# A change to a kernel

A Trainium2 kernel in Tile. Each change is traced through the code before it is run; then its result is given, and at the end why.

## The inputs

From the reference program:

~~~python
D_MODEL = 1024
BATCH = 1
SEQ = 256
DEPTH = 2
GRID_W = 64
CTX_LEN = 256
HEAD_DIM = 128
N_Q_HEADS = 8
N_KV_HEADS = 2
Q_PER_KV = N_Q_HEADS // N_KV_HEADS
ATTN_WIDTH = N_Q_HEADS * HEAD_DIM
KV_WIDTH = N_KV_HEADS * HEAD_DIM
WINDOW = 128
BLOCK = 128
BAND = BLOCK + 2 * WINDOW
N_FREQ = HEAD_DIM // 4
ROPE_BASE = 10000.0
D_RNN = D_MODEL
N_RNN_BLOCKS = 8
RNN_BLOCK_W = D_RNN // N_RNN_BLOCKS
CONV_W = 4
CONV_LEFT = 2
LRU_C = 8.0
N_BRANCH = 2
D_FF = ((8 * D_MODEL + 3 * 256 - 1) // (3 * 256)) * 256
IN_SIZES = (D_RNN, D_RNN, ATTN_WIDTH, KV_WIDTH, KV_WIDTH, N_BRANCH * D_MODEL)
IN_WIDTH = sum(IN_SIZES)
MOD_CHUNKS = 6
EPS = 1e-6
NEG_INF = -1e30
kernel_name = 'hybrid_rglru_swa_diffusion_block'
_drawn_inputs = setup_inputs
def setup_inputs(seed: int = 0) -> dict:
    key = jax.random.key(seed)
    ks = jax.random.split(key, 24)
    f32 = jnp.float32
    def nrm(k, shape, scale):
        return jax.random.normal(k, shape, f32) * scale
    L = DEPTH
    a0 = jax.random.uniform(ks[15], (L, 2, D_RNN), f32, 0.9, 0.999)
    return {
        'x': nrm(ks[0], (BATCH, SEQ, D_MODEL), 1.0),
        'c': nrm(ks[1], (BATCH, D_MODEL), 1.0),
        'ctx': nrm(ks[2], (BATCH, CTX_LEN, D_MODEL), 1.0),
        'c_ctx': nrm(ks[3], (D_MODEL,), 1.0),
        'w_mod': nrm(ks[4], (L, D_MODEL, MOD_CHUNKS * D_MODEL), 0.5 * D_MODEL ** -0.5),
        'b_mod': nrm(ks[5], (L, MOD_CHUNKS * D_MODEL), 0.02),
        'g_mix_pre': 1.0 + nrm(ks[6], (L, D_MODEL), 0.02),
        'g_mix_post': 1.0 + nrm(ks[7], (L, D_MODEL), 0.02),
        'g_ffn_pre': 1.0 + nrm(ks[8], (L, D_MODEL), 0.02),
        'g_ffn_post': 1.0 + nrm(ks[9], (L, D_MODEL), 0.02),
        'w_in': nrm(ks[10], (L, D_MODEL, IN_WIDTH), D_MODEL ** -0.5),
        'conv_w': nrm(ks[11], (L, CONV_W, D_RNN), CONV_W ** -0.5),
        'conv_b': nrm(ks[12], (L, D_RNN), 0.02),
        'lru_wa': nrm(ks[13], (L, 2, N_RNN_BLOCKS, RNN_BLOCK_W, RNN_BLOCK_W), RNN_BLOCK_W ** -0.5),
        'lru_ba': nrm(ks[14], (L, 2, D_RNN), 0.02),
        'lru_wx': nrm(ks[16], (L, 2, N_RNN_BLOCKS, RNN_BLOCK_W, RNN_BLOCK_W), RNN_BLOCK_W ** -0.5),
        'lru_bx': nrm(ks[17], (L, 2, D_RNN), 0.02),
        'lru_lam': jnp.log(a0) - jnp.log1p(-a0),
        'attn_sink': nrm(ks[18], (L, N_Q_HEADS), 0.5),
        'w_o_rnn': nrm(ks[19], (L, D_RNN, D_MODEL), D_RNN ** -0.5),
        'w_o_attn': nrm(ks[20], (L, ATTN_WIDTH, D_MODEL), ATTN_WIDTH ** -0.5),
        'w_out': nrm(ks[21], (L, D_MODEL, D_MODEL), D_MODEL ** -0.5),
        'w_ffn_in': nrm(ks[22], (L, D_MODEL, 2 * D_FF), D_MODEL ** -0.5),
        'w_ffn_out': nrm(ks[23], (L, D_FF, D_MODEL), D_FF ** -0.5),
    }
def setup_inputs(seed=0):
    import zlib
    import numpy as np
    out = dict(_drawn_inputs(seed))
    spreads = {}
    factors = {'g_mix_pre': 5.113,
     'g_mix_post': 6.603,
     'g_ffn_pre': 5.045,
     'g_ffn_post': 6.941,
     'lru_ba': 8.0,
     'lru_bx': 8.0,
     'attn_sink': 8.0}
    for name, (base, spread) in spreads.items():
        noise = np.random.default_rng([zlib.crc32(name.encode()), seed]).standard_normal(out[name].shape)
        drawn = base * np.exp(spread * noise) if base else spread * noise
        out[name] = jnp.asarray(drawn.astype(out[name].dtype))
    for name, factor in factors.items():
        out[name] = (out[name] * factor).astype(out[name].dtype)
    return out
~~~

## The kernel

This version passes the check below. Parts that the changes do not touch are left out, as marked.

~~~python
import math
from contextlib import ExitStack
import concourse.bass as bass
import concourse.tile as tile
from concourse import mybir
from concourse._compat import with_exitstack
F32 = mybir.dt.float32
F32R = mybir.dt.float32r
BF16 = mybir.dt.bfloat16
AF = mybir.ActivationFunctionType
ALU = mybir.AluOpType
AX = mybir.AxisListType
PSUM = bass.MemoryType.PSUM
P = 128
D = 1024
KD = 8
S = 256
T = 512
L = 2
NH = 8
NKV = 2
HD = 128
FF = 2816
NF = FF // P
GRID_W = 64
SCALE = HD ** -0.5
EPS = 1e-6
FF_PARTS = ((0, 6), (6, 14), (14, 22))
VEC = {}
# ... lines 30 to 41 left out
NVEC = _off
XR, GR, Q, K_, V_, GA, GB = 0, 8, 16, 24, 26, 28, 36
def layer_units(l):
    def col(sa, a, sb, b):
        return ("col", l, sa, a, sb, b)
# ... lines 47 to 78 left out
def unit_width(u):
    if u[0] == "lru":
        return 1024
    if u[0] == "row":
        return u[4] * 512
    return 2048
UNITS = layer_units(0) + layer_units(1)
MOD_CHUNKS = [(0, 2), (0, 3), (0, 4), (0, 5), (1, 0), (1, 1), (1, 2), (1, 3), (1, 4), (1, 5)]
class Unit:
    def __init__(self, his, los):
        self.his = his
        self.los = los
    def hi(self, off, n):
        s, o = divmod(off, 1024)
        return self.his[s][:, o:o + n]
    def lo(self, off, n):
        s, o = divmod(off, 1024)
        return self.los[s][:, o:o + n]
@with_exitstack
def tile_hybrid_block(ctx: ExitStack, tc: tile.TileContext, xin, wstream, mod_start, mod_stream,
                      vec, g_mix_post, g_ffn_post, b_mod, sink, consts, out):
    nc = tc.nc
    ctx.enter_context(tc.manual_schedule(engines={mybir.EngineType.PE, mybir.EngineType.SP}))
    V, A, G, PE = nc.vector, nc.scalar, nc.gpsimd, nc.tensor
    cst = ctx.enter_context(tc.tile_pool(name="cst", bufs=1))
    wl = ctx.enter_context(tc.tile_pool(name="wl", bufs=3))
    wh = ctx.enter_context(tc.tile_pool(name="wh", bufs=4))
    tp = ctx.enter_context(tc.tile_pool(name="tp", bufs=31))
    up = ctx.enter_context(tc.tile_pool(name="up", bufs=9))
    sm = ctx.enter_context(tc.tile_pool(name="sm", bufs=24))
    pm = ctx.enter_context(tc.tile_pool(name="pm", bufs=4, space=PSUM))
    pa = ctx.enter_context(tc.tile_pool(name="pa", bufs=4, space=PSUM))
    uid = [0]
    def nm(s):
        uid[0] += 1
        return f"{s}{uid[0]}"
    def tt(shape, dt=F32):
        return tp.tile(shape, dt, tag="T", name=nm("t"))
    def pair():
        return tt([P, 2, T], F32R)
    parts = {}
    def piece(key, per, shape, dt):
        t, i = parts.get(key, (None, per))
        if i == per:
            t, i = tt([P, per] + shape, dt), 0
        parts[key] = (t, i + 1)
        return t[:, i]
    def pairn(n, key):
        return pair() if n == T else piece(key, 2, [2, n], F32R)
    def gate_tile(n, key):
        return piece((key, n), 2 * T // n, [n], F32)
    def ut(shape, dt=F32):
        return up.tile(shape, dt, tag="U", name=nm("u"))
    def col(n=1, dt=F32):
        return sm.tile([P, n], dt, tag=f"c{n}", name=nm("c"))
    def mmb():
        return pm.tile([P, T], F32, tag="mm", name=nm("pm"))
    def auxb(shape=(P, T)):
        return pa.tile(list(shape), F32, tag="aux", name=nm("pa"))
    KO = (0, 2, 1, 3, 4, 6, 5, 7)
    def hi_copy(eng, dst, src):
        if eng == "A":
            A.copy(dst, src)
        else:
            V.tensor_copy(dst, src)
    def lo_sub(eng, dst, src, hi):
        (G if eng == "G" else V).tensor_tensor(out=dst, in0=src, in1=hi.bitcast(F32), op=ALU.subtract)
    def split_psum(ps_ap, hi_ap, lo_ap):
        A.copy(hi_ap, ps_ap)
        lo_sub("V", lo_ap, ps_ap, hi_ap)
    def split_sb(src, hi_ap, lo_ap, hi="V", lo="V"):
        hi_copy(hi, hi_ap, src)
        lo_sub(lo, lo_ap, src, hi_ap)
    def mm(o, w, x, start, stop):
        PE.matmul(o, lhsT=w, rhs=x, start=bool(start), stop=bool(stop))
    def mm3(o, ah, al, bh, bl, first, last):
        mm(o, ah, bh, first, False)
        mm(o, ah, bl, False, False)
        mm(o, al, bh, False, last)
# ... lines 158 to 160 left out
    hi_pat = ["A"]
    hi_n = [0]
    def dma_next():
        u = next(dma_units, None)
        if u is None:
            return
        w = unit_width(u)
        raw = wl.tile([P, 2048], F32, tag="wl", name=nm("wl"))
        nc.sync.dma_start(out=raw[:, :w],
                          in_=wstream[woff[0]:woff[0] + P * w].rearrange("(p w) -> p w", p=P))
        woff[0] += P * w
        raws.append((raw, w))
    part_units = []
    def split_half(big=False):
        if not part_units or part_units[-1][3]:
            if not raws:
                return
            raw, w = raws.pop(0)
            part_units.append([raw, w, Unit([], []), False, 0])
        p = part_units[-1]
        raw, w, u, _, s0 = p
        n = min(1024, w - s0)
        if big:
            hi, lo = tt([P, 1024], F32R), tt([P, 1024], F32R)
        else:
            hi = wh.tile([P, 1024], F32R, tag="wh", name=nm("wh"))
            lo = wh.tile([P, 1024], F32R, tag="wlo", name=nm("wlo"))
        hi_copy(hi_pat[0][hi_n[0] % len(hi_pat[0])], hi[:, :n], raw[:, s0:s0 + n])
        lo_sub("V", lo[:, :n], raw[:, s0:s0 + n], hi[:, :n])
        hi_n[0] += 1
        u.his.append(hi)
        u.los.append(lo)
        p[4] = s0 + n
        p[3] = p[4] >= w
    def split_next():
        split_half()
        if part_units and not part_units[-1][3]:
            split_half()
    def unit(presplit=True):
        if not part_units:
            split_half()
        if not part_units[0][3]:
            split_half()
        u = part_units.pop(0)[2]
        dma_next()
        if presplit and not part_units:
            split_next()
        return u
    def proj_into(ps, u, off, src, n0, n1):
        for k in range(KD):
            mm3(ps[:, n0:n1], u.hi(off + k * P, P), u.lo(off + k * P, P),
                src[k][:, 0, n0:n1], src[k][:, 1, n0:n1], k == 0, k == KD - 1)
    def proj_many(targets, src, n0, n1, k0=0, k1=KD):
        for k in range(k0, k1):
            for ps, u, off in targets:
                mm3(ps[:, n0:n1], u.hi(off + k * P, P), u.lo(off + k * P, P),
                    src[k][:, 0, n0:n1], src[k][:, 1, n0:n1], k == 0, k == KD - 1)
    def proj(u, off, src, n0, n1, bank=mmb):
        ps = bank()
        proj_into(ps, u, off, src, n0, n1)
        return ps
    vt = cst.tile([P, NVEC], F32, name="vt")
    nc.sync.dma_start(out=vt, in_=vec)
    ct = cst.tile([P, 1024], F32, name="ct")
    A.dma_start(out=ct, in_=consts)
    sk = cst.tile([P, 2, L * NH], F32, name="sk")
    A.dma_start(out=sk[:, 0, :], in_=sink.partition_broadcast(P))
# ... lines 228 to 231 left out
    negh = cst.tile([P, 1], F32, name="negh")
    G.memset(negh, -0.5)
    def vcol(key, i=0, n=1):
        return vt[:, VEC[key] + i:VEC[key] + i + n]
    def mean_sq(src):
        ss = col()
        junk = ut([P, D], BF16)
        A.activation(out=junk[:, :src.shape[-1]], in_=src, func=AF.Square, scale=D ** -0.5, accum_out=ss)
        return ss
    def rstd_of(s0, s1=None):
        ms = col()
        if s1 is None:
            V.tensor_scalar(out=ms, in0=s0, scalar1=EPS, scalar2=None, op0=ALU.add)
        else:
            V.scalar_tensor_tensor(out=ms, in0=s0, scalar=EPS, in1=s1, op0=ALU.add, op1=ALU.add)
        r = col()
        G.tensor_tensor(out=r, in0=ms, in1=negh, op=ALU.pow)
        return r
    def h_block(h, ft, c0, c1, ps, ab, lo):
        a, b = ab[:, 0, ft:ft + 1], ab[:, 1, ft:ft + 1]
        hi = h[ft][:, 0, c0:c1]
        A.activation(out=hi, in_=ps, func=AF.Identity, scale=a, bias=b)
        h32 = ut([P, S])[:, :c1 - c0]
        V.tensor_scalar(out=h32, in0=ps, scalar1=a, scalar2=b, op0=ALU.mult, op1=ALU.add)
        lo_sub(lo, h[ft][:, 1, c0:c1], h32, hi)
    def x_transposed(xn, ft, ps):
        for i, x in enumerate(xn):
            PE.transpose(ps[:, i * P:(i + 1) * P], x[:, ft * P:(ft + 1) * P], ident)
    sc_ = cst.tile([P, 16], F32, name="silu_c")
    A.activation(out=sc_, in_=vt[:, 0:16], func=AF.Silu)
    cmod = (sc_[:, 0:8], sc_[:, 8:16])
    chi = cst.tile([P, 16], F32R, name="chi")
    V.tensor_copy(chi, sc_)
    clo = cst.tile([P, 16], F32R, name="clo")
    lo_sub("V", clo, sc_, chi)
    st = tt([P, KD, 4, 32], F32R)
    for i, src in enumerate((chi[:, 0:8], chi[:, 8:16], clo[:, 0:8], clo[:, 8:16])):
        V.tensor_copy(st[:, :, i, :], src.unsqueeze(2).to_broadcast([P, KD, 32]))
    ab_t = {}
    def ab_of(key):
        if key not in ab_t:
            ab_t[key] = cst.tile([P, 2, 2, 8], F32, name=f"ab{key[0]}{key[1]}")
        return ab_t[key]
    mod_raw = []
    def start_dma(ft):
        raw = wl.tile([P, 2048], F32, tag="wl", name=nm("wl"))
        nc.sync.dma_start(out=raw, in_=mod_start[ft * P * 2048:(ft + 1) * P * 2048].rearrange("(p w) -> p w", p=P))
        mod_raw.append(raw)
    mod_hl = {}
    def start_split(ft):
        raw = mod_raw.pop(0)
        his, los = [], []
        for i in range(2):
            hi, lo = tt([P, 1024], F32R), tt([P, 1024], F32R)
            hi_copy("A", hi, raw[:, i * 1024:(i + 1) * 1024])
            lo_sub("V" if i == 0 or ft % 2 else "G", lo, raw[:, i * 1024:(i + 1) * 1024], hi)
            his.append(hi)
            los.append(lo)
        mod_hl[ft] = Unit(his, los)
    def start_mod(ft):
        u = mod_hl.pop(ft)
        ps = auxb((P, 2 * P))
        for k in range(KD):
            w = st[:, k].rearrange("p a b -> p (a b)")
            mm(ps, w, u.hi(k * 256, 256), k == 0, False)
            mm(ps, w, u.lo(k * 256, 256), False, k == KD - 1)
        row = ut([P, 2 * P])
        A.copy(row, ps)
        return row
    bsc = cst.tile([P, 8], F32, name="bsc")
    V.tensor_scalar(out=bsc, in0=vcol(("bmod", 0), 8, 8), scalar1=1.0, scalar2=None, op0=ALU.add)
    def start_ab(ft, row):
        ab = ab_of((0, 0))
        ps = auxb((P, 2, 4, 32))
        for ch in range(2):
            PE.transpose(ps[:, ch].rearrange("p a b -> p (a b)"), row[:, ch * P:(ch + 1) * P], ident)
        d = sm.tile([P, 2, 2], F32, tag="d22", name=nm("c"), bufs=3)
        e = sm.tile([P, 2, 2], F32, tag="e22", name=nm("c"), bufs=3)
        V.tensor_copy(e, ps[:, :, 2:4, 0])
        V.tensor_tensor(out=d, in0=ps[:, :, 0:2, 0], in1=e, op=ALU.add)
        V.tensor_scalar(out=ab[:, :, 1, ft], in0=d[:, 0, :], scalar1=vcol(("bmod", 0), ft), scalar2=None, op0=ALU.add)
        V.tensor_scalar(out=ab[:, :, 0, ft], in0=d[:, 1, :], scalar1=bsc[:, ft:ft + 1],
                        scalar2=vcol(("gmp", 0), ft), op0=ALU.add, op1=ALU.mult)
    def kv_step(uk, uv, psk, psv, src, k, halves):
        first, last = k == KO[0], k == KO[-1]
        for n0, n1 in halves:
            if uk:
                for g in range(NKV):
                    mm3(psk[g][:, n0:n1], uk.hi(g * 1024 + k * P, P), uk.lo(g * 1024 + k * P, P),
                        src[k][:, 0, n0:n1], src[k][:, 1, n0:n1], first, last)
            if uv:
                for t in range(n0 // P, n1 // P):
                    tok = slice(t * P, (t + 1) * P)
                    mm3(psv[t // 2][:, t % 2, :], src[k][:, 0, tok], src[k][:, 1, tok],
                        uv.hi(k * 256, 256), uv.lo(k * 256, 256), first and t % 2 == 0, last and t % 2 == 1)
# ... lines 327 to 338 left out
        V.tensor_scalar(out=x_t[t], in0=x_t[t], scalar1=r, scalar2=None, op0=ALU.mult)
    psk = [mmb() for _ in range(NKV)]
    psv = [pm.tile([P, 2, 2 * HD], F32, tag="mm", name=nm("pm")) for _ in range(2)]
    for i in range(KD + 3):
# ... lines 343 to 350 left out
        if i < 2:
            split_next()
        if 1 <= i <= KD:
            ft = i - 1
# ... lines 355 to 365 left out
    dma_next()
    split_next()
    V.tensor_scalar(out=sk[:, 1, :], in0=sk[:, 0, :], scalar1=-1.0, scalar2=None, op0=ALU.mult)
    bfc = cst.tile([P, 3, P], BF16, name="bfc")
# ... lines 370 to 372 left out
    ones_r = cst.tile([P, P], F32R, name="ones_r")
    V.tensor_copy(ones_r, ones)
    lam = vt[:, VEC["lam", 0]:VEC["lam", 0] + 32]
    lt = [cst.tile([P, 32], F32, name=f"lam{i}") for i in range(5)]
    e, z, z2, q_, nsp = lt
    nal = q_
    def softplus_table():
        V.tensor_scalar(out=nal, in0=lam, scalar1=-1.0, scalar2=None, op0=ALU.mult)
        V.tensor_tensor(out=nal, in0=nal, in1=lam, op=ALU.min)
        A.activation(out=e, in_=nal, func=AF.Exp)
        A.activation(out=z, in_=e, func=AF.Ln)
        V.tensor_tensor(out=z, in0=nal, in1=z, op=ALU.subtract)
        V.scalar_tensor_tensor(out=e, in0=z, scalar=1.0, in1=e, op0=ALU.add, op1=ALU.mult)
        V.tensor_scalar(out=z2, in0=e, scalar1=2.0, scalar2=None, op0=ALU.add)
        V.reciprocal(out=z2, in_=z2)
        V.tensor_tensor(out=z, in0=e, in1=z2, op=ALU.mult)
        V.tensor_tensor(out=z2, in0=z, in1=z, op=ALU.mult)
        V.tensor_scalar(out=q_, in0=z2, scalar1=1.0 / 17, scalar2=1.0 / 15, op0=ALU.mult, op1=ALU.add)
        for d in (13, 11, 9, 7, 5, 3, 1):
            V.tensor_tensor(out=q_, in0=q_, in1=z2, op=ALU.mult)
            V.tensor_scalar(out=q_, in0=q_, scalar1=1.0 / d, scalar2=None, op0=ALU.add)
        V.tensor_tensor(out=q_, in0=q_, in1=z, op=ALU.mult)
        V.tensor_scalar(out=z, in0=lam, scalar1=-1.0, scalar2=0.0, op0=ALU.mult, op1=ALU.max)
        V.scalar_tensor_tensor(out=z, in0=q_, scalar=2.0, in1=z, op0=ALU.mult, op1=ALU.add)
        V.tensor_scalar(out=nsp, in0=z, scalar1=-8.0, scalar2=None, op0=ALU.mult)
        V.tensor_scalar(out=e, in0=z, scalar1=4.0, scalar2=None, op0=ALU.mult)
# ... lines 399 to 404 left out
    def mod_dma():
        if mod_i[0] < len(pieces):
            i = mod_i[0]
            mod_i[0] += 1
            raw = tt([P, D])
            nc.sync.dma_start(out=raw, in_=mod_stream[i * P * D:(i + 1) * P * D].rearrange("(p w) -> p w", p=P))
            mod_q.append(raw)
    def mod_gen():
        mod_dma()
        yield
        for l, ch in MOD_CHUNKS:
            nv = 2 if (l == 0 or ch < 2) else 1
            accs = [tt([P, D]) for _ in range(nv)]
            for k in range(KD):
                if (l, ch, k) != (0, 2, 0) and not mod_q:
                    mod_dma()
                raw = mod_q.pop(0)
                mod_dma()
                for s in range(nv):
                    if k == 0:
                        V.tensor_scalar(out=accs[s], in0=raw, scalar1=cmod[s][:, 0:1], scalar2=None, op0=ALU.mult)
                    else:
                        V.scalar_tensor_tensor(out=accs[s], in0=raw, scalar=cmod[s][:, k:k + 1], in1=accs[s],
                                               op0=ALU.mult, op1=ALU.add)
                if k == KD - 1 and ch in (2, 5):
                    gs = []
                    brow = tt([P, D])
                    nc.sync.dma_start(out=brow[0:1, :], in_=b_mod[l:l + 1, ch * D:(ch + 1) * D])
                    for s in range(nv):
                        G.tensor_tensor(out=accs[s][0:1, :], in0=accs[s][0:1, :], in1=brow[0:1, :], op=ALU.add)
                    for s in range(nv):
                        g = tt([P, D])
                        nc.sync.dma_start(out=g, in_=g_post[ch][l].partition_broadcast(P))
                        gs.append(g)
                if k < KD - 1:
                    yield
            pending.append((l, ch, accs, gs if ch in (2, 5) else None))
            yield
    pending = []
    held = []
    HELD = ((1, 3), (1, 4), (1, 5))
    def reduce_mod(l, ch, accs, gs, bank=auxb):
        pss = []
        for s, acc in enumerate(accs):
            if ch in (2, 5):
                for hf in range(2):
                    pss.append(bank())
                    PE.matmul(pss[-1], lhsT=ones, rhs=acc[:, hf * T:(hf + 1) * T], start=True, stop=True)
            else:
                pss.append(bank())
                for ft in range(KD):
                    PE.matmul(pss[-1][:, 2 * ft:2 * ft + 2], lhsT=acc[:, ft * P:(ft + 1) * P], rhs=ones[:, 0:2],
                              start=True, stop=True)
        def finish():
            if ch in (2, 5):
                for i, ps in enumerate(pss):
                    g = gs[i // 2][:, (i % 2) * T:(i % 2 + 1) * T]
                    V.tensor_tensor(out=g, in0=g, in1=ps, op=ALU.mult)
                for s, g in enumerate(gs):
                    gg[l, ch, s] = g
                return
            which, is_sc = divmod(ch, 3)
            ab = ab_of((l, which))
            for s, ps in enumerate(pss):
                dst = ab[:, s, 1 - is_sc, :]
                V.tensor_tensor(out=dst, in0=ps[:, 0:16].rearrange("p (f two) -> p f two", two=2)[:, :, 0],
                                in1=vcol(("bmod", l), ch * 8, 8), op=ALU.add)
                if is_sc:
                    V.scalar_tensor_tensor(out=dst, in0=dst, scalar=1.0,
                                           in1=vcol(("gfp" if which else "gmp", l), 0, 8),
                                           op0=ALU.add, op1=ALU.mult)
        return finish
    mods = mod_gen()
    def tick(n=1):
        while pending:
            p = pending.pop(0)
            if p[:2] in HELD:
                held.append(p)
            else:
                reduce_mod(*p)()
        for _ in range(n):
            if pending:
                break
            next(mods, None)
    for l in range(L):
        need = l < L - 1
        N = T if need else S
        NT = N // P
        HALVES = ((0, S), (S, T))[:N // S]
        def rope(ps, dst, ctx_too):
            qf = ut([P, S])
            qs = ut([P, S])
            V.tensor_tensor(out=qf, in0=ps[:, :S], in1=ropeC, op=ALU.mult)
            for blk in range(4):
                A.copy(qs[blk * 32:blk * 32 + 32, :], ps[(blk ^ 1) * 32:(blk ^ 1) * 32 + 32, :S])
            G.tensor_tensor(out=qs, in0=qs, in1=ropeS, op=ALU.mult)
            if ctx_too:
                split_psum(ps[:, S:T], dst[:, 0, S:T], dst[:, 1, S:T])
            V.tensor_tensor(out=qf, in0=qf, in1=qs, op=ALU.add)
            split_sb(qf, dst[:, 0, :S], dst[:, 1, :S])
# ... lines 505 to 507 left out
        for g in range(NKV):
            rope(psk[g], kT[g], True)
        for t2 in range(2):
            split_psum(psv[t2], vhi[:, 2 * t2:2 * t2 + 2, :], vlo[:, 2 * t2:2 * t2 + 2, :])
        def scores(hd, q):
            k = kT[hd // 4]
            snk = l * NH + hd
            jobs = [(0, 0), (1, 0)] + ([(2, S), (3, S)] if need else [])
            nj = len(jobs)
            pss = []
            mx, ngm, rs, se, rc = (col(4) for _ in range(5))
            for qt, k0 in jobs:
# ... lines 520 to 522 left out
                qc = slice(qt * P, (qt + 1) * P)
                mm(o, q[:, 0, qc], k[:, 0, k0:T], True, False)
                if qt < 2:
                    mo = (1 - qt) * P
                    mm(ps[:, mo:mo + P], bfc[:, 0, :], bfc[:, 1 + qt, :], False, False)
                mm(o, q[:, 0, qc], k[:, 1, k0:T], False, False)
                mm(o, q[:, 1, qc], k[:, 0, k0:T], False, True)
                pss.append(o)
                if qt < 2:
                    V.reduce_max(out=mx[:, qt:qt + 1], in_=o, axis=AX.X)
                elif qt == 3:
                    V.reduce_max(out=mx[:, 2:4], in_=ps.rearrange("p (a b) -> p a b", a=2), axis=AX.X)
            V.tensor_scalar(out=ngm[:, :nj], in0=mx[:, :nj], scalar1=-SCALE, scalar2=sk[:, 1, snk:snk + 1],
                            op0=ALU.mult, op1=ALU.min)
            probs = []
            for qt, k0 in jobs:
                if qt < 3:
                    pt = ut([P, T])
                pr = pt[:, :T] if qt < 2 else pt[:, (qt - 2) * S:(qt - 1) * S]
                A.activation(out=pr, in_=pss[qt], func=AF.Exp, scale=SCALE, bias=ngm[:, qt:qt + 1],
                             accum_out=rs[:, qt:qt + 1])
                probs.append(pr)
            A.activation(out=se[:, :nj], in_=ngm[:, :nj], func=AF.Exp, bias=sk[:, 0, snk:snk + 1])
            def normalise():
                V.tensor_tensor(out=rs[:, :nj], in0=rs[:, :nj], in1=se[:, :nj], op=ALU.add)
                V.reciprocal(out=rc[:, :nj], in_=rs[:, :nj])
                for qt, _ in jobs:
                    V.tensor_scalar(out=probs[qt], in0=probs[qt], scalar1=rc[:, qt:qt + 1], scalar2=None,
                                    op0=ALU.mult)
            return probs, normalise
        def probs_transposed(probs):
            ph = []
            for q0, kt0 in [(0, 0), (0, 2)] + ([(2, 0)] if need else []):
                ps = pm.tile([P, 2, S], F32, tag="mm", name=nm("pm"))
                for k2 in range(2):
                    for q2 in range(2):
                        PE.transpose(ps[:, k2, q2 * P:(q2 + 1) * P],
                                     probs[q0 + q2][:, (kt0 + k2) * P:(kt0 + k2 + 1) * P], ident)
                d = pair()
                split_psum(ps.rearrange("p a b -> p (a b)"), d[:, 0, :], d[:, 1, :])
                ph.append(d)
            return ph
        def weighted_values(hd, ph):
            g = hd // 4
            po = auxb()
            jobs = [(0, [(ph[kt // 2], kt % 2, kt) for kt in range(4)])]
            if need:
                jobs.append((S, [(ph[2], kt, 2 + kt) for kt in range(2)]))
            for o0, ks in jobs:
                for i, (d, k2, kt) in enumerate(ks):
                    vs = slice(g * HD, (g + 1) * HD)
                    mm3(po[:, o0:o0 + S], vhi[:, kt, vs], vlo[:, kt, vs],
                        d[:, 0, k2 * S:(k2 + 1) * S], d[:, 1, k2 * S:(k2 + 1) * S], i == 0, i == len(ks) - 1)
            o = pairn(N, "o")
            split_psum(po[:, :N], o[:, 0, :N], o[:, 1, :N])
            return o
        oT = []
        ga = []
        qp, prb = {}, {}
        pts = {}
        for i in range(NH + 3):
            if i < NH:
                if i % 2 == 0:
                    u = unit(need or i > 0)
                psq = proj(u, (i % 2) * 1024, h, 0, N)
                qp[i] = pairn(N, "q")
                rope(psq, qp[i], need)
            if 1 <= i <= NH:
                prb[i - 1], norm_fn = scores(i - 1, qp.pop(i - 1))
            if i < NH and not need:
                if i % 2 == 0:
                    ug = unit()
                p1 = proj(ug, (i % 2) * 1024, h, 0, N)
                gate = gate_tile(N, "ga")
                A.activation(out=gate, in_=p1[:, :N], func=AF.Tanh, scale=0.5)
                ga.append(gate)
            if i >= 3:
                oT.append(weighted_values(i - 3, pts.pop(i - 3)))
            if 1 <= i <= NH:
                norm_fn()
            if 2 <= i <= NH + 1:
                pts[i - 2] = probs_transposed(prb.pop(i - 2))
        tb = []
        def gated_attn(j):
            u = unit()
            p1 = proj(u, 0, h, 0, N)
            th = ut([P, T])[:, :N]
            A.activation(out=th, in_=p1[:, :N], func=AF.Tanh, scale=0.5)
            p2 = proj(u, 1024, oT, 0, N)
            tb.append(gate_tile(N, "tb"))
            V.scalar_tensor_tensor(out=tb[j], in0=th, scalar=1.0, in1=p2[:, :N], op0=ALU.add, op1=ALU.mult)
        if need:
            tick()
            softplus_table()
            for j in range(KD):
                gated_attn(j)
                tick(2)
        yg = [None] * KD
        def conv(n, ps):
            xa = ut([P, 2, S])
            pv = ps.rearrange("p (s t) -> p s t", s=2)
            cw = [vcol(("cw", l), k * 8 + n) for k in range(4)]
            xf = xa.rearrange("p s t -> p (s t)")
            A.activation(out=xf, in_=ps, func=AF.Identity, scale=cw[2], bias=vcol(("cb", l), n))
            for kk, sh in ((0, -2), (1, -1), (3, 1)):
                o = xa[:, :, max(0, -sh):S - max(0, sh)]
                V.scalar_tensor_tensor(out=o, in0=pv[:, :, max(0, sh):S + min(0, sh)], scalar=cw[kk], in1=o,
                                       op0=ALU.mult, op1=ALU.add)
            xp = pair()
            split_sb(xf, xp[:, 0, :], xp[:, 1, :])
            return xf, xp
        def gates(n, i, u, xp):
            ri = []
            for dr in range(2):
                rt = tt([P, 2, T])
                for m, bk in ((0, "ba"), (1, "bx")):
                    ps = auxb()
                    wo = (i * 4 + dr * 2 + m) * P
                    mm3(ps, u.hi(wo, P), u.lo(wo, P), xp[:, 0, :], xp[:, 1, :], True, True)
                    A.activation(out=rt[:, m, :], in_=ps, func=AF.Sigmoid, bias=vcol((bk, l), dr * 8 + n))
                ri.append(rt)
            return ri
        def decays(n, ri, xf):
            ust = tt([P, 2, T])
            for dr in range(2):
                rt = ri[dr]
                li = l * 16 + dr * 8 + n
                A.activation(out=ust[:, dr, :], in_=rt[:, 0, :], func=AF.Tanh, scale=hsp[:, li:li + 1])
                A.activation(out=rt[:, 0, :], in_=rt[:, 0, :], func=AF.Exp, scale=nsp[:, li:li + 1])
                G.tensor_tensor(out=rt[:, 1, :], in0=rt[:, 1, :], in1=xf, op=ALU.mult)
            return ust
        def recur(n, ri, ust, gel):
            for dr in range(2):
                b, a, hs = ust[:, dr, :], ri[dr][:, 0, :], ri[dr][:, 1, :]
                V.scalar_tensor_tensor(out=b, in0=a, scalar=1.0, in1=b, op0=ALU.add, op1=ALU.mult)
                V.tensor_tensor(out=b, in0=b, in1=hs, op=ALU.mult)
                if dr == 0:
                    V.tensor_tensor_scan(out=hs[:, S:T], data0=a[:, S:T], data1=b[:, S:T], initial=0.0,
                                         op0=ALU.mult, op1=ALU.add)
                    V.tensor_tensor_scan(out=hs[:, 0:S], data0=a[:, 0:S], data1=b[:, 0:S],
                                         initial=hs[:, T - 1:T], op0=ALU.mult, op1=ALU.add)
                else:
                    V.tensor_tensor_scan(out=hs[:, ::-1], data0=a[:, ::-1], data1=b[:, ::-1], initial=0.0,
                                         op0=ALU.mult, op1=ALU.add)
            y = ri[0][:, 1, :N]
            V.tensor_tensor(out=y, in0=y, in1=ri[1][:, 1, :N], op=ALU.add)
            V.tensor_tensor(out=y, in0=y, in1=gel, op=ALU.mult)
            d = pairn(N, "yg")
            split_sb(y, d[:, 0, :N], d[:, 1, :N], lo="G")
            yg[n] = d
        hi_pat[0] = "AV"
        def finish_group(prev, stage):
            if not prev:
                return
            if stage == 0:
                for c in prev:
                    c["u"] = decays(c["n"], c["r"], c["x"])
            elif stage == 1:
                for c in prev:
                    A.activation(out=c["u"], in_=c["u"], func=AF.Sqrt)
            else:
                c = prev[stage - 2]
                recur(c["n"], c["r"], c["u"], c["g"])
        prev = None
        for n0 in range(0, KD, 2):
            u = unit(False)
            px = [proj(u, i * 1024, h, 0, T) for i in range(2)]
            finish_group(prev, 0)
            xa = [conv(n0, px[0])]
            split_next()
            finish_group(prev, 1)
            u = unit(False)
            pg = [proj(u, i * 1024, h, 0, N) for i in range(2)]
            xa.append(conv(n0 + 1, px[1]))
            split_half()
            finish_group(prev, 2)
            if not need:
                gated_attn(n0 // 2)
                split_half()
            finish_group(prev, 3)
            u = unit(False)
            cur = []
            for i, (xf, xp) in enumerate(xa):
                cur.append({"n": n0 + i, "x": xf, "r": gates(n0 + i, i, u, xp)})
            split_next()
            for i in range(2):
                g = ut([P, T])[:, :N]
                A.activation(out=g, in_=pg[i][:, :N], func=AF.Gelu_apprx_tanh)
                cur[i]["g"] = g
            prev = cur
        hi_pat[0] = "A"
        finish_group(prev, 0)
        finish_group(prev, 1)
        if need:
            for j in range(KD):
                if j % 2 == 0:
                    u = unit()
                p1 = proj(u, (j % 2) * 1024, h, 0, N)
                gate = gate_tile(N, "ga")
                A.activation(out=gate, in_=p1[:, :N], func=AF.Tanh, scale=0.5)
                ga.append(gate)
                if j in (0, 1):
                    finish_group(prev, 2 + j)
                else:
                    tick(1)
        else:
            for j in range(4, KD):
                gated_attn(j)
                if j in (4, 5):
                    finish_group(prev, j - 2)
        mg = []
        for j in range(KD):
            if j % 2 == 0:
                u = unit()
            p2 = proj(u, (j % 2) * 1024, yg, 0, N)
            z_ = ut([P, T])[:, :N]
            V.scalar_tensor_tensor(out=z_, in0=ga[j], scalar=1.0, in1=p2[:, :N], op0=ALU.add, op1=ALU.mult)
            V.tensor_tensor(out=z_, in0=z_, in1=tb[j], op=ALU.add)
            d = pairn(N, "mg")
            A.activation(out=d[:, 0, :N], in_=z_, func=AF.Copy, scale=0.5)
            V.scalar_tensor_tensor(out=d[:, 1, :N], in0=z_, scalar=0.5, in1=d[:, 0, :N].bitcast(F32),
                                   op0=ALU.mult, op1=ALU.subtract)
            mg.append(d)
            if need:
                tick(1)
        if need:
            x_t = []
            for t in range(4):
                xt = tt([P, D])
                nc.sync.dma_start(out=xt, in_=xin[t * P:(t + 1) * P, :])
                x_t.append(xt)
        def row_mm(ps, u, kk, srcs, t, first, last):
            tok = slice(t * P, (t + 1) * P)
            for i, k in enumerate(kk):
                mm3(ps, srcs[k][:, 0, tok], srcs[k][:, 1, tok], u.hi(i * 512, 512), u.lo(i * 512, 512),
                    first and i == 0, last and i == len(kk) - 1)
        ybank = {}
        def row_acc(srcs, ks, first):
            for ch in range(2):
                for i in range(0, len(ks), 4):
                    u = unit()
                    for t in range(NT):
                        if first and i == 0:
                            ybank[t, ch] = mmb()
                        row_mm(ybank[t, ch], u, ks[i:i + 4], srcs, t, first and i == 0, False)
        def row_out(srcs, ks, m_t, first):
            groups = [ks[i:i + 4] for i in range(0, len(ks), 4)]
            ng = len(groups)
            for ch in range(2):
                pss = [mmb() for _ in range(NT)]
                for gi in range(ng):
                    u = unit()
                    for t in range(NT):
                        row_mm(pss[t], u, groups[gi], srcs, t, gi == 0, gi == ng - 1)
# ... lines 777 to 782 left out
        class Chain:
            def __init__(self, t, which, m, first):
                self.t, self.m, self.first = t, m, first
                self.g = gg[l, which, t // 2]
            def half0(self, ps):
                m0 = self.m[:, :T]
                src = ps
                if not (self.first or ybank):
                    V.tensor_tensor(out=m0, in0=ps, in1=m0, op=ALU.add)
                    src = m0
                self.s0 = mean_sq(src)
                V.tensor_tensor(out=m0, in0=src, in1=self.g[:, :T], op=ALU.mult)
            def half1(self, ps):
                src = ps
                if not (self.first or ybank):
                    src = self.m[:, T:]
                    V.tensor_tensor(out=src, in0=ps, in1=src, op=ALU.add)
                s1 = mean_sq(src)
                self.m1 = ut([P, T])
                V.tensor_tensor(out=self.m1, in0=src, in1=self.g[:, T:], op=ALU.mult)
                self.r = rstd_of(s1, self.s0)
            def add(self, then=None):
                x = x_t[self.t]
                q = []
                for cs, m in ((slice(0, T), self.m[:, :T]), (slice(T, D), self.m1)):
                    V.scalar_tensor_tensor(out=x[:, cs], in0=m, scalar=self.r, in1=x[:, cs],
                                           op0=ALU.mult, op1=ALU.add)
                    if then:
                        then(self.t, cs, x)
                    else:
                        q.append(mean_sq(x[:, cs]))
                self.q = q
            def rstd(self):
                self.r = rstd_of(*self.q)
            def norm(self, eng="V"):
                for cs in (slice(0, T), slice(T, D)):
                    o, i = self.m[:, cs], x_t[self.t][:, cs]
                    if eng == "A":
                        A.activation(out=o, in_=i, func=AF.Copy, scale=self.r)
                    else:
                        V.tensor_scalar(out=o, in0=i, scalar1=self.r, scalar2=None, op0=ALU.mult)
        def transposed(xn):
            w = len(xn) * P
            per = T // w
            out_ = []
            for f0 in range(0, KD, per):
                ps = auxb((P, per, w))
                for f in range(per):
                    x_transposed(xn, f0 + f, ps[:, f, :])
                    out_.append(ps[:, f, :])
            return out_
        def row_out_both(srcs, ks, m_t, which, first, hn, ab, make_steps):
# ... lines 835 to 837 left out
            for gi in range(2):
                u = unit()
                for t in range(4):
                    row_mm(pss[t], u, groups[gi], srcs, t, gi == 0, gi == 1)
            us = [unit(), unit(False)]
            with tc.manual_schedule():
                for t in range(4):
                    ch_[t].half0(pss[t])
                pss = [mmb() for _ in range(4)]
                def rows(t, gi):
                    row_mm(pss[t], us[gi], groups[gi], srcs, t, gi == 0, gi == 1)
# ... lines 849 to 862 left out
                rows(3, 0)
                split_half()
                c.norm()
                split_half()
                rows(2, 1)
                tr = transposed(m_t[0:2])
                rows(3, 1)
                c, d = ch_[2], ch_[3]
                lo = "VGVGVGVG"
                for i, ft in enumerate(KO):
                    h_block(hn, ft, 0, S, tr[ft], ab[:, 0], lo[i])
                    if i == 0:
                        uA = unit(False)
                    if i in (3, 5):
                        split_half()
                uB = unit(False)
                c.half1(pss[2])
                d.half1(pss[3])
# ... lines 881 to 889 left out
                for k in KO:
                    if k == KO[6]:
                        tr = transposed(m_t[2:4])
                    stepB(k, 0, S)
                for i, ft in enumerate(KO):
                    h_block(hn, ft, S, T, tr[ft], ab[:, 1], lo[i])
                for k in KO:
                    stepA(k, S, T)
                split_half()
                split_half()
                for k in KO:
                    stepB(k, S, T)
        def row_out_lat(srcs, ks, m_t, which, first, hn, ab):
# ... lines 903 to 905 left out
            def more(big):
                while len(part_units) < 1 or not part_units[0][3]:
                    split_half(big)
                us.append(unit(False))
            def bank(t, ch):
                return ybank[t, ch] if ybank else mmb()
            def rows(ps, t, ch, gi):
                row_mm(ps, us[2 * ch + gi], groups[gi], srcs, t, gi == 0 and not ybank, gi == 1)
            def store(t, cs, x):
                nc.sync.dma_start(out=out[t * P:(t + 1) * P, cs], in_=x[:, cs])
            with tc.manual_schedule():
                more(False)
                more(False)
                c, d = ch_
                ps = bank(0, 0)
                rows(ps, 0, 0, 0)
                rows(ps, 0, 0, 1)
                more(True)
                more(True)
                c.half0(ps)
                ps = bank(0, 1)
# ... lines 927 to 936 left out
                d.half0(ps)
                if not hn:
                    ps = bank(1, 1)
                    rows(ps, 1, 1, 0)
                    rows(ps, 1, 1, 1)
                    d.half1(ps)
                    d.add(store)
                    return None
                split_half()
                split_half()
                uA = unit(False)
                ps = bank(1, 1)
                rows(ps, 1, 1, 0)
                tr = [auxb((P, 2, S)) for _ in range(4)]
                def turn(t):
                    for ft in range(KD):
                        PE.transpose(tr[ft // 2][:, ft % 2, t * P:(t + 1) * P], m_t[t][:, ft * P:(ft + 1) * P], ident)
                turn(0)
                split_half()
                split_half()
                uB = unit(False)
                rows(ps, 1, 1, 1)
                fin = [reduce_mod(*p, bank=mmb) for p in held]
                d.half1(ps)
                d.add()
                d.rstd()
                for f in fin[:2]:
                    f()
                d.norm()
                turn(1)
                for i, ft in enumerate(KO):
                    h_block(hn, ft, 0, S, tr[ft // 2][:, ft % 2, :], ab[:, 0], "VG"[i % 2])
                fin[2]()
                pf = [pm.tile([P, 2, S], F32, tag="mm", name=nm("pm")) for _ in range(2)]
                for p, u in zip(pf, (uA, uB)):
                    for k in KO:
                        for i in range(2):
                            mm3(p[:, i, :], u.hi(i * 1024 + k * P, P), u.lo(i * 1024 + k * P, P),
                                hn[k][:, 0, :], hn[k][:, 1, :], not i and k == KO[0], i and k == KO[-1])
                split_half()
                split_half()
                return pf
        def ff_gate(p1, p2):
            sg = ut([P, T])[:, :N]
            A.activation(out=sg, in_=p1[:, :N], func=AF.Silu)
            V.tensor_tensor(out=sg, in0=p2[:, :N], in1=sg, op=ALU.mult)
            d = pairn(N, "f")
            split_sb(sg, d[:, 0, :N], d[:, 1, :N], lo="G")
            return d
        m_t = [tt([P, D]) for _ in range(NT)]
        h2 = [pairn(N, "h2") for _ in range(KD)]
        fs = {}
        ks = list(range(KD))
        ab = ab_of((l, 1))
        if need:
            psf = []
            def ff_steps(uA, uB):
                psf.extend(mmb() for _ in range(4))
                def step(u, p):
                    def f(k, n0, n1):
                        for i in range(2):
                            mm3(p[i][:, n0:n1], u.hi(i * 1024 + k * P, P), u.lo(i * 1024 + k * P, P),
                                h2[k][:, 0, n0:n1], h2[k][:, 1, n0:n1], k == KO[0], k == KO[-1])
                    return f
                return step(uA, psf[0:2]), step(uB, psf[2:4])
            row_out_both(mg, ks, m_t, 2, True, h2, ab, ff_steps)
            fs[0] = ff_gate(psf[0], psf[1])
            fs[1] = ff_gate(psf[2], psf[3])
        else:
            pf = row_out_lat(mg, ks, m_t, 2, True, h2, ab)
            for i in range(2):
                fs[i] = ff_gate(pf[i][:, 0, :], pf[i][:, 1, :])
        for pi, (f0, f1) in enumerate(FF_PARTS):
            for f in range(f0, f1):
                if f in fs:
                    continue
                u = unit()
                p1 = proj(u, 0, h2, 0, N, mmb if need else auxb)
                p2 = proj(u, 1024, h2, 0, N, mmb if need else auxb)
                fs[f] = ff_gate(p1, p2)
                tick(3 if need else 1)
            if pi == 0:
                y_t = [tt([P, D]) for _ in range(NT)]
            ks = list(range(f0, f1))
            if pi < len(FF_PARTS) - 1:
                if need:
                    row_out(fs, ks, y_t, pi == 0)
                else:
                    row_acc(fs, ks, pi == 0)
            fs = fs if pi == len(FF_PARTS) - 1 else {}
        if need:
            h = [pair() for _ in range(KD)]
            psk, psv = [], []
            def kv_steps(uk, uv):
                psk.extend(mmb() for _ in range(NKV))
                psv.extend(pm.tile([P, 2, 2 * HD], F32, tag="mm", name=nm("pm")) for _ in range(2))
                def sk_(k, n0, n1):
                    kv_step(uk, None, psk, psv, h, k, ((n0, n1),))
                def sv_(k, n0, n1):
                    kv_step(None, uv, psk, psv, h, k, ((n0, n1),))
                return sk_, sv_
            row_out_both(fs, ks, y_t, 5, False, h, ab_of((l + 1, 0)), kv_steps)
        else:
            row_out_lat(fs, ks, y_t, 5, False, None, None)
def _consts():
    import numpy as np
# ... lines 1043 to 1057 left out
def _layout(inputs):
    import numpy as np
    w = {k: np.asarray(v) for k, v in inputs.items()}
    def colt(l, src, ct):
        return w[src][l][:, ct * P:(ct + 1) * P].reshape(KD, P, P).transpose(1, 0, 2)
    parts = []
    for u in UNITS:
        l = u[1]
        if u[0] == "col":
            a = np.stack([colt(l, u[2], u[3]), colt(l, u[4], u[5])], axis=1)
        elif u[0] == "v":
            a = w["w_in"][l][:, V_ * P:(V_ + 2) * P].reshape(KD, P, 256).transpose(1, 0, 2)
        elif u[0] == "lru":
            n = u[2]
            a = np.stack([np.stack([w[k][l, d, n + i] for d in range(2) for k in ("lru_wa", "lru_wx")])
# ... lines 1073 to 1078 left out
    def mod(l, ch, k):
        return np.ascontiguousarray(w["w_mod"][l][k * P:(k + 1) * P, ch * D:(ch + 1) * D]).reshape(-1)
# ... lines 1081 to 1084 left out
    def put(key, a):
        a = np.asarray(a).reshape(-1, P).T
        vec[:, VEC[key]:VEC[key] + a.shape[1]] = a
# ... lines 1088 to 1110 left out
def kernel(**inputs):
    import numpy as np
    import concourse.bacc as bacc
    from concourse.bass_utils import run_bass_kernel_spmd
    nc = bacc.Bacc("TRN2", target_bir_lowering=False, num_devices=1)
    arrays, args = {}, {}
    for name, a in _layout(inputs).items():
        a = np.ascontiguousarray(a)
        arrays[f"in_{name}"] = a
        args[name] = nc.dram_tensor(f"in_{name}", a.shape, mybir.dt.from_np(a.dtype), kind="ExternalInput").ap()
    args["out"] = nc.dram_tensor("out_0", (S, D), F32, kind="ExternalOutput").ap()
    with tile.TileContext(nc) as tc:
        tile_hybrid_block(tc, **args)
    r = run_bass_kernel_spmd(nc, [arrays], core_ids=[0])
    return np.asarray(r.results[0]["out_0"]).reshape(1, S, D)
~~~

## The check

Each version is built for the chip and then run in the instruction-level simulator with its race detector on. The run must end, and the outputs must be finite and agree with the reference within bounds. A version can fail by a data race, a semaphore race, a deadlock, NaN or inf, wrong values, a read of memory that it has not written, or a refusal by the build. The simulator fills memory that was never written with NaN and refuses most reads of bytes that still belong to an earlier tile. Tile gives a tile its slot at its first write; tiles of one tag take their slots in the order in which the code first writes them, while other ready work may be reordered; a deadlock over slots is found when the kernel is built.

## Change 1, to the kernel above

~~~diff
--- before.py
+++ after.py
@@ -603,14 +603,21 @@
             if 2 <= i <= NH + 1:
                 pts[i - 2] = probs_transposed(prb.pop(i - 2))
         tb = []
+        def gated_mm(j, presplit):
+            u = unit(presplit)
+            p1 = proj(u, 0, h, 0, N)
+            p2 = proj(u, 1024, oT, 0, N)
+            th = ut([P, T])[:, :N]
+            def gate():
+                A.activation(out=th, in_=p1[:, :N], func=AF.Tanh, scale=0.5)
+            def finish():
+                tb.append(gate_tile(N, "tb"))
+                V.scalar_tensor_tensor(out=tb[j], in0=th, scalar=1.0, in1=p2[:, :N], op0=ALU.add, op1=ALU.mult)
+            return gate, finish
         def gated_attn(j):
-            u = unit()
-            p1 = proj(u, 0, h, 0, N)
-            th = ut([P, T])[:, :N]
-            A.activation(out=th, in_=p1[:, :N], func=AF.Tanh, scale=0.5)
-            p2 = proj(u, 1024, oT, 0, N)
-            tb.append(gate_tile(N, "tb"))
-            V.scalar_tensor_tensor(out=tb[j], in0=th, scalar=1.0, in1=p2[:, :N], op0=ALU.add, op1=ALU.mult)
+            gate, finish = gated_mm(j, True)
+            gate()
+            finish()
         if need:
             tick()
             softplus_table()
@@ -670,49 +677,78 @@
             d = pairn(N, "yg")
             split_sb(y, d[:, 0, :N], d[:, 1, :N], lo="G")
             yg[n] = d
-        hi_pat[0] = "AV"
-        def finish_group(prev, stage):
-            if not prev:
-                return
-            if stage == 0:
-                for c in prev:
-                    c["u"] = decays(c["n"], c["r"], c["x"])
-            elif stage == 1:
-                for c in prev:
-                    A.activation(out=c["u"], in_=c["u"], func=AF.Sqrt)
-            else:
-                c = prev[stage - 2]
+        def sqrts(prev):
+            for c in prev:
+                A.activation(out=c["u"], in_=c["u"], func=AF.Sqrt)
+        def decay(prev, i):
+            if prev:
+                c = prev[i]
+                c["u"] = decays(c["n"], c["r"], c["x"])
+        def finish_channel(prev, i):
+            if prev:
+                c = prev[i]
                 recur(c["n"], c["r"], c["u"], c["g"])
         prev = None
-        for n0 in range(0, KD, 2):
-            u = unit(False)
-            px = [proj(u, i * 1024, h, 0, T) for i in range(2)]
-            finish_group(prev, 0)
-            xa = [conv(n0, px[0])]
-            split_next()
-            finish_group(prev, 1)
-            u = unit(False)
-            pg = [proj(u, i * 1024, h, 0, N) for i in range(2)]
-            xa.append(conv(n0 + 1, px[1]))
-            split_half()
-            finish_group(prev, 2)
-            if not need:
-                gated_attn(n0 // 2)
-                split_half()
-            finish_group(prev, 3)
-            u = unit(False)
-            cur = []
-            for i, (xf, xp) in enumerate(xa):
-                cur.append({"n": n0 + i, "x": xf, "r": gates(n0 + i, i, u, xp)})
-            split_next()
-            for i in range(2):
-                g = ut([P, T])[:, :N]
-                A.activation(out=g, in_=pg[i][:, :N], func=AF.Gelu_apprx_tanh)
-                cur[i]["g"] = g
-            prev = cur
-        hi_pat[0] = "A"
-        finish_group(prev, 0)
-        finish_group(prev, 1)
+        with tc.manual_schedule():
+            hi_pat[0] = "AV"
+            for n0 in range(0, KD, 2):
+                u = unit(False)
+                px = [proj(u, 0, h, 0, T)]
+                split_half()
+                split_half()
+                decay(prev, 0)
+                xa = [conv(n0, px[0])]
+                px.append(proj(u, 1024, h, 0, T))
+                split_half()
+                decay(prev, 1)
+                if prev:
+                    sqrts(prev)
+                finish_channel(prev, 0)
+                u = unit(False)
+                pg = [proj(u, i * 1024, h, 0, N) for i in range(2)]
+                xa.append(conv(n0 + 1, px[1]))
+                if not need:
+                    split_half()
+                gel = []
+                for i in range(2):
+                    gel.append(ut([P, T])[:, :N])
+                    A.activation(out=gel[i], in_=pg[i][:, :N], func=AF.Gelu_apprx_tanh)
+                if not need:
+                    gate, fin = gated_mm(n0 // 2, False)
+                    split_half()
+                finish_channel(prev, 1)
+                split_half()
+                if not need:
+                    gate()
+                split_half()
+                if not need:
+                    fin()
+                u = unit(False)
+                cur = []
+                for i, (xf, xp) in enumerate(xa):
+                    cur.append({"n": n0 + i, "x": xf, "r": gates(n0 + i, i, u, xp), "g": gel[i]})
+                prev = cur
+            hi_pat[0] = "A"
+            decay(prev, 0)
+            decay(prev, 1)
+            if need:
+                sqrts(prev)
+            else:
+                gate, fin = gated_mm(4, False)
+                split_half()
+                split_half()
+                sqrts(prev)
+                gate()
+                fin()
+                split_half()
+                finish_channel(prev, 0)
+                split_half()
+                gate, fin = gated_mm(5, False)
+                gate()
+                fin()
+                finish_channel(prev, 1)
+                split_half()
+                split_half()
         if need:
             for j in range(KD):
                 if j % 2 == 0:
@@ -722,14 +758,12 @@
                 A.activation(out=gate, in_=p1[:, :N], func=AF.Tanh, scale=0.5)
                 ga.append(gate)
                 if j in (0, 1):
-                    finish_group(prev, 2 + j)
+                    finish_channel(prev, j)
                 else:
                     tick(1)
         else:
-            for j in range(4, KD):
+            for j in (6, 7):
                 gated_attn(j)
-                if j in (4, 5):
-                    finish_group(prev, j - 2)
         mg = []
         for j in range(KD):
             if j % 2 == 0:
~~~

### Trace

1. The diff, hunk by hunk.
 - `gated_attn` is split into `gated_mm` (unit, two `mm` banks, a U tile `th`) with closures `gate` (A Tanh) and `finish` (`tb` tile, tag T, V write).
 - `finish_group` becomes `sqrts`, `decay` and `finish_channel`, which touch ri, ust (tag T) and the yg pieces.
 - The group loop moves inside `tc.manual_schedule()` with a new order of splits (tags wh, wlo), conv, gelu, decay and recur.
 - The tail after the loop is also in the block. For layer 1 it holds gated 4 and 5 and both last channels.
 - After the block, layer 0 calls `finish_channel(prev, j)`, and layer 1 runs `gated_attn` for 6 and 7.

2. Are units consumed in the same order? Old: XR, GR, (gated), lru. The new code calls `unit(False)` for XR and GR, `gated_mm` for the gated unit, then `unit(False)` for lru. The tail takes 4 and 5, then 6 and 7. The sequences are identical. `layer_units` is partly left out, but the order of takes has not moved.

3. Do the weight slots (4 of wh, 4 of wlo) suffice in layer 0?
 - On entry XR is split (slots 0, 1). Two `split_half` put GR in 2, 3.
 - After `proj(u, 1024, ...)` the lru half takes slot 0, whose last reader `proj(u, 0, ...)` is earlier on PE.
 - The next XR takes slots 1 and 2, freed by the second px and by pg[0].
 - The next GR takes slot 3 (freed by pg[1]) and slot 0 (freed by `gates`). Every release stands earlier in the text. This closes.

4. Can the four `mm` banks cycle in layer 1, with six per group?
 - px0, px1, pg0, pg1 fill them. p1 takes px0's, read by `conv(n0, px[0])`; p2 takes px1's, read by `conv(n0 + 1, px[1])` before `gated_mm`.
 - The next px0 and px1 take the pg banks, read by the gelus. The next pg pair takes p1 and p2, read by `gate()` and `fin()`.
 - In the tail, gated 4 takes two banks already free, and gated 5 takes the px pair or others already read. All readers precede their reuse.

5. U tiles, 9 slots: the most at one point is gel1 of the previous pair, xa0, xa1, gel0, gel1 and `th`, six tiles. `xf` of the previous pair is last read in `decay`, before the second conv. This closes.

6. Values: recur for channel i needs ust after Sqrt. `sqrts(prev)` comes after both decays and before `finish_channel(prev, 0)` in every group, and in the tails. In `gated_mm`, `th` is written by `gate()` before `fin()` in every use. `gel[i]` is written before `cur` takes it. Nothing is read unwritten.

7. Tag T has 31 slots of 4 KiB. The block now also holds V, A and G to the written order, so enough releases must be able to happen without waiting for a tile's first write or for anything that stands behind it on its engine. Layer 0 at the tail:
 - h 8; tb 4 (`gate_tile(512)` holds 2 per tile); yg 6; ri 4; ust 2.
 - The mod generator has had 17 advances: accumulators 2, one raw ahead, gg for (0,2) 2.
 - The sum is 29. No new T tile is written in the block after that. This closes.

8. Layer 1: which T tiles live through the block?
 - Layer 0 makes 1 + 16 + 6 + 8 + 60 = 91 tick advances; the generator needs 81 yields, so all chunks are done. `HELD` keeps (1,3), (1,4), (1,5): with `nv` = 1 that is 3 accumulators plus one `gs` tile. gg[1, 2, 0] is one more. Total 5, all read only in the later row phase.
 - h 8 pairs, read by `gated_attn(7)`. oT: `pairn(256)` packs 2 per tile, so 4. ga: 4 per tile, so 2. x_t[0] and x_t[1], the residual: 2.
 - Base: 5 + 8 + 4 + 2 + 2 = 21.

9. Group n0 = 0 adds only xp0, xp1, tb tile 1 and ri, well below 31. Group n0 = 6:
 - Start: 21 + tb 1 + yg 2 (channels 0 to 3) + ri 4 = 28.
 - `decay(prev, 0)` 29, xp0 30, `decay(prev, 1)` 31.
 - Does `finish_channel(prev, 0)` then fail to place yg tile 3? Inside `recur`, ust of channel 4 is last read by the scans and ri[1] by the y add, both before the split that writes d. That gives 31 - 2 + 1 = 30, then 29 when ri[0] goes.
 - xp1 30. `fin()` for j = 3 uses tb tile 1. `finish_channel(prev, 1)` frees 3: 27. The gates bring four ri and free the two xp: 29, with a peak of 30. The loop fits.

10. The layer 1 tail:
 - `decay(prev, 0)` and `decay(prev, 1)` write two ust tiles: 29 + 2 = 31, all slots taken.
 - Then `gate, fin = gated_mm(4, False)`, two `split_half`, `sqrts(prev)`, `gate()`, `fin()`.
 - `fin()` runs `tb.append(gate_tile(N, "tb"))` with N = 256. `piece` has per = 2·512/256 = 4, and j = 4 is the fifth entry, so a new T tile is made and V writes it: the 32nd.

11. Does anything free a T slot before that write?
 - ri and ust of channels 6 and 7 are released only by `finish_channel(prev, 0)` and `(prev, 1)`, V work written after `fin()`; V is in written order here.
 - Could PE finish with h or oT first? They are needed by gated 5, 6 and 7. The next `split_half` has its `lo_sub` on V, behind the blocked `fin()`, so later weights never arrive.
 - ga, yg and tb tile 1 are read in the mg phase, later still. The held tiles and x_t go later yet. No release is reachable.

12. Does the count contradict the passing code? There `finish_group(prev, 0)` and `(prev, 1)` also lead to 31, then `gated_attn(4)` wants its tb tile. But there only PE and SP are in manual order, so V work of `recur` that is ready may move ahead of the tb write. Its scans and y add need no new T tile and release ust and ri[1]. The same freedom explains old n0 = 6, where xp1 would be the 32nd in written order. The new block removes exactly that freedom on V.

13. Weighing: slots of weights, banks, U tiles, values and the layer 0 tail close. The layer 1 tail asks for a 32nd T tile whose releases all sit behind the asking instruction. The count rests on printed allocations; the left-out k and v tile lines concern tiles already dead, so they can only leave it unchanged. Forecast: a cycle over T slots, found while the kernel is built.

Verdict before the run: it deadlocks (chance of passing: 8 in 100).

### Result

The version deadlocked.

~~~text
DeadlockException: Deadlock detected!
Tile wl1699_9819 (needed by I-9820, InstDMACopy from kernel.py::169) is waiting for a slot of tag 'wl' of pool 'wl' (bufs=3); all of that tag's slots are held by wl1662_9598, wl1677_9658, wl1691_9744.
Tile t1685_9722 (needed by I-9723, InstTensorScalarPtr from kernel.py::615) is waiting for a slot of tag 'T' of pool 'tp' (bufs=31); all of that tag's slots are held by t1016_5747, t1028_5821, t1092_6292, t1128_6515, t1155_6673, t1165_6741, t1166_6742, t1167_6743, t1168_6744, t1169_6745, t1170_6746, t1171_6747, t1172_6748, t1314_7544, t1370_7859, t1399_7987, t1419_8122, t1467_8384, t1487_8478, t1523_8720, t1550_8865, t1596_9157, t1642_9449, t1663_9600, t1666_9611, t1669_9622, t1672_9633, t1675_9644, t1676_9651, t717_4021, t718_4023.
Tile wh1704_9876 (needed by I-9878, InstTensorCopy from kernel.py::141) is waiting for a slot of tag 'wh' of pool 'wh' (bufs=4); all of that tag's slots are held by wh1686_9724, wh1689_9740, wh1695_9810, wh1697_9814.
If the tiles on a line above must be live at the same time, raise bufs= for their tag or give some of them another tag.
  line 1156, in kernel: with tile.TileContext(nc) as tc:
~~~

## Trying a fix

Steps 10 and 11 found this fault. Tile t1685_9722, asked for by InstTensorScalarPtr I-9723 at line 615, is the fifth "tb" entry that `fin()` writes. The 31 holders include the ri and ust tiles whose V readers stand behind that write; the wl and wh lines follow from it.

~~~diff
--- before.py
+++ after.py
@@ -740,7 +740,7 @@
                 sqrts(prev)
                 gate()
+                split_half()
+                finish_channel(prev, 0)
                 fin()
-                split_half()
-                finish_channel(prev, 0)
                 split_half()
                 gate, fin = gated_mm(5, False)
~~~

Starting from 31 tiles, `recur` for channel 6 drops its ust and ri[1] before the split asks for the fourth yg tile, which gives 30. The new tb tile then fits even before G has finished with ri[0]. The tile `th` and the bank of p2 live a little longer, but gated 5 finds two other banks and U stays below 9. The weight halves keep their order. What remains is a later fault that this deadlock may have hidden. Chance of passing: 88 in 100.

The patched version passed the check.

The run confirms that releases from channel 6's `recur` suffice for the new `tb` tile, and that no later fault was hidden; the patched version was not run on a chip. It cures the fault: V really runs in another order. It gives up finishing gated 4 ahead of that `recur`. Placing `finish_channel(prev, 0)` right after `sqrts(prev)` would be another place to mend, untested here.

## Why change 1 failed

The deciding rule is that a tile takes its slot at its first write, while an engine in manual order cannot pass a blocked instruction; it comes from the stated Tile behaviour and `with tc.manual_schedule():`. Before the change V was outside that order in these lines, so `recur` work that was ready could release slots first.

On a chip. The build stops while the instructions are being ordered, so no program exists and nothing reaches a chip.

The trace in hindsight. The forecast was right, by the real cause. Steps 9 to 11 decided it, on the base of 21 tiles from step 8. Two steps hold a false count. Step 5 puts `th` beside `gel1` of the previous pair, but `th` gets its slot at its write in `gate()`, which is written after `finish_channel(prev, 1)`, the last reader of that `gel1`; in written order the most is five U tiles, and the conclusion stands. The other is in step 8, "1 + 16 + 6 + 8 + 60 = 91 tick advances". `if pending: break` cuts `tick(3)` short: 31 advances precede the feed-forward loop, 50 more take 19 of its 20 ticks, and the last makes 3 calls that reach no further yield, so 84 calls. The 81 yields are still reached and the five modulation tiles stand. The result also settles step 13's doubt about the left-out key and value tiles: the 31 holders leave no room for them. The patched version passed with a reorder of the tail alone, which bears out the cause.

To carry over. When a change puts a further engine under a manual schedule, recount the live tiles of each shared tag at every first write in written order, and include tiles held over from far-off code. Check that enough releases, on whatever engine they fall, can happen without waiting for that write or for anything that stands behind it.
